# A change to a kernel

A Trainium2 kernel in Tile. Each change is traced through the code before it is run; then its result is given, and at the end why.

## The inputs

From the reference program:

~~~python
D_MODEL = 1024
BATCH = 1
SEQ = 512
DEPTH = 2
CTX_LEN = 256
GRID_W = 64
N_MIXERS = 3
N_MOD = 9
MACARON_WEIGHT = 0.5
D_FF = 256 * ((8 * D_MODEL // 3 + 255) // 256)
NORM_EPS = 1e-6
ROPE_THETA = 10000.0
Q_BLOCK = 128
DA_HEAD_DIM = 64
DA_HEADS = D_MODEL // (2 * DA_HEAD_DIM)
DA_WIDTH = DA_HEADS * 2 * DA_HEAD_DIM
HG_KEY = 128
HG_VAL = 128
HG_HEADS = D_MODEL // HG_VAL
HG_KW = HG_HEADS * HG_KEY
HG_VW = HG_HEADS * HG_VAL
HG_CHUNK = 64
GQA_HEAD_DIM = 128
GQA_Q_HEADS = D_MODEL // GQA_HEAD_DIM
GQA_KV_HEADS = GQA_Q_HEADS // 4
GQA_GROUP = GQA_Q_HEADS // GQA_KV_HEADS
GQA_Q_W = GQA_Q_HEADS * GQA_HEAD_DIM
GQA_KV_W = GQA_KV_HEADS * GQA_HEAD_DIM
N_DA = (DEPTH + N_MIXERS - 1) // N_MIXERS
N_HG = (DEPTH + N_MIXERS - 2) // N_MIXERS
N_GQA = (DEPTH + N_MIXERS - 3) // N_MIXERS
kernel_name = "hybrid_interleaved_dit_block"
_drawn_inputs = setup_inputs
def setup_inputs(seed: int = 0) -> dict:
    key = jax.random.key(seed)
    ks = jax.random.split(key, 24)
    def nrm(k, shape, scale):
        return scale * jax.random.normal(k, shape, jnp.float32)
    def gain(k, shape):
        return 1.0 + 0.02 * jax.random.normal(k, shape, jnp.float32)
    return {
        "x": nrm(ks[0], (BATCH, SEQ, D_MODEL), 1.0),
        "c": nrm(ks[1], (BATCH, D_MODEL), 1.0),
        "ctx": nrm(ks[2], (BATCH, CTX_LEN, D_MODEL), 1.0),
        "c_ctx": nrm(ks[3], (D_MODEL,), 1.0),
        "w_mod": nrm(ks[4], (DEPTH, D_MODEL, N_MOD * D_MODEL), 0.5 * D_MODEL ** -0.5),
        "b_mod": nrm(ks[5], (DEPTH, N_MOD * D_MODEL), 0.01),
        "norm_g": gain(ks[6], (DEPTH, 6, D_MODEL)),
        "ffn_w_in": nrm(ks[7], (DEPTH, 2, D_MODEL, 2 * D_FF), D_MODEL ** -0.5),
        "ffn_w_out": nrm(ks[8], (DEPTH, 2, D_FF, D_MODEL), D_FF ** -0.5),
        "da_w_qkv": nrm(ks[9], (N_DA, D_MODEL, 3 * DA_WIDTH), D_MODEL ** -0.5),
        "da_lambda": nrm(ks[10], (N_DA, 4, DA_HEAD_DIM), 0.1),
        "da_subln": gain(ks[11], (N_DA, 2 * DA_HEAD_DIM)),
        "da_w_o": nrm(ks[12], (N_DA, DA_WIDTH, D_MODEL), DA_WIDTH ** -0.5),
        "hg_w_in": nrm(ks[13], (N_HG, D_MODEL, 3 * HG_KW + 2 * HG_VW), D_MODEL ** -0.5),
        "hg_lower_bound": nrm(ks[14], (2, DEPTH, HG_KW), 0.5),
        "hg_norm": gain(ks[15], (N_HG, HG_VAL)),
        "hg_w_o": nrm(ks[16], (N_HG, HG_VW, D_MODEL), HG_VW ** -0.5),
        "gqa_w_qkv": nrm(ks[17], (N_GQA, D_MODEL, GQA_Q_W + 2 * GQA_KV_W), D_MODEL ** -0.5),
        "gqa_q_norm": gain(ks[18], (N_GQA, GQA_HEAD_DIM)),
        "gqa_k_norm": gain(ks[19], (N_GQA, GQA_HEAD_DIM)),
        "gqa_w_o": nrm(ks[20], (N_GQA, GQA_Q_W, D_MODEL), GQA_Q_W ** -0.5),
    }
def setup_inputs(seed=0):
    import zlib
    import numpy as np
    out = dict(_drawn_inputs(seed))
    spreads = {}
    factors = {'norm_g': 3.425, 'da_subln': 7.79, 'hg_lower_bound': 5.276, 'hg_norm': 8.0}
    for name, (base, spread) in spreads.items():
        noise = np.random.default_rng([zlib.crc32(name.encode()), seed]).standard_normal(out[name].shape)
        drawn = base * np.exp(spread * noise) if base else spread * noise
        out[name] = jnp.asarray(drawn.astype(out[name].dtype))
    for name, factor in factors.items():
        out[name] = (out[name] * factor).astype(out[name].dtype)
    return out
~~~

## The kernel

This version passes the check below. Parts that the changes do not touch are left out, as marked.

~~~python
import bisect
import math
from contextlib import ExitStack
from functools import partial
from itertools import chain
import concourse.bass as bass
import concourse.tile as tile
from concourse import mybir
from concourse._compat import with_exitstack
F32 = mybir.dt.float32
F32R = mybir.dt.float32r
U32 = mybir.dt.uint32
AF = mybir.ActivationFunctionType
ALU = mybir.AluOpType
AX = mybir.AxisListType
PSUM = bass.MemoryType.PSUM
DRAM = bass.MemoryType.DRAM
P = 128
D = 1024
KC = D // P
NLAT = 512
NCTX = 256
NTOK = NLAT + NCTX
LT = NLAT // P
CT = NCTX // P
NT = LT + CT
DFF = 2816
FC = DFF // P
EPS = 1e-6
HEADS = 8
TAIL = 5
NPAIR = HEADS // 2
LAM_INIT = 0.8 - 0.6 * math.exp(-0.3 * 0)
GROUPS = [(0, 1), (1, 3), (4, 3), (7, 3), (10, 3), (13, 3), (16, 3), (19, 3)]
@with_exitstack
def kernel_body(
    ctx: ExitStack,
    tc: tile.TileContext,
    x: bass.AP,
# ... lines 40 to 60 left out
):
    nc = tc.nc
    ctx.enter_context(tc.manual_schedule())
    def pool(name, bufs=1, space=None, side=None):
        kw = {}
        if space is not None:
            kw["space"] = space
        if side is not None:
            kw["side"] = side
        return tc.tile_pool(name=name, bufs=bufs, reuse_waits="tile", **kw)
    dram = ctx.enter_context(tc.tile_pool(name="dram", bufs=1, space=DRAM))
    per = ctx.enter_context(pool("per"))
    rawp = ctx.enter_context(pool("rawp", 3))
    hlp = ctx.enter_context(pool("hlp", 3))
    sm = ctx.enter_context(pool("sm", 4))
    cur = {}
    def tmp(shape, dtype=F32):
        return cur["tmp"].tile(shape, dtype, tag="tmp", name="tmp")
    mmp = ctx.enter_context(pool("ps_mm", 2, PSUM))
    tpp = ctx.enter_context(pool("ps_tp", 3, PSUM))
    gvp = ctx.enter_context(pool("ps_gv", 1, PSUM))
    def ps_mm(shape):
        return mmp.tile(shape, F32, tag="mm", name="mm")
    def ps_tp(shape):
        return tpp.tile(shape, F32, tag="tp", name="tp")
    def ps_gv(shape):
        return gvp.tile(shape, F32, tag="gv", name="gv")
    x_d = dram.tile([NT, P, D], F32, name="x_d")
    gg_d = [dram.tile([2, D], F32, name=f"gg_d{i}") for i in range(6)]
    on_d = [[dram.tile([P, NTOK], F32, name=f"on_d{l}_{h}") for h in range(HEADS)] for l in range(2)]
    st_d = {
        (p, w): dram.tile([4, 2, 2, 32, NTOK], F32, name=f"st_d{p}{w}") for p in range(NPAIR) for w in "qk"
    }
    ident = per.tile([P, P], F32, name="ident")
    ones = per.tile([P, 1], F32, name="ones")
    epsc = per.tile([P, 1], F32, name="epsc")
    halfc = per.tile([P, 1], F32, name="halfc")
    cs = per.tile([P, KC, 2], F32, name="cs")
    pick = per.tile([P, 2, 32], F32, name="pick")
    bm = per.tile([P, 2, 9, KC], F32, name="bm")
    ng = per.tile([P, 2, 6, KC], F32, name="ng")
    modF = per.tile([P, 2, 9, KC, 2], F32, name="modF")
    Af = per.tile([P, 6, KC, 2], F32, name="Af")
    GGf = per.tile([P, 6, 2, KC], F32, name="GGf")
    craw = sm.tile([P, KC, 2], F32, name="craw", bufs=1)
# ... lines 106 to 113 left out
    class Jobs:
        def __init__(self):
            self.jobs = []
            self.pos = {}
            self.loaded = 0
            self.done = 0
            self.raws = {}
            self.res = {}
            self.limit = 0
            self.load_limit = 1 << 30
            self.gates = {}
            self.open = {True}
            self.units = []
        def add(self, key, src, shape, use, gate=None, unit=False):
            self.pos[key] = len(self.jobs)
            if gate is not None:
                self.gates[len(self.jobs)] = gate
            if unit:
                self.units.append(len(self.jobs))
            self.jobs.append((key, src, shape, use))
        def load_to(self, n):
            while self.loaded < min(n, len(self.jobs), self.load_limit):
                key, src, shape, _ = self.jobs[self.loaded]
                r = rawp.tile(shape, F32, tag="raw", name="raw")
                nc.sync.dma_start(out=r, in_=src)
                self.raws[self.loaded] = r
                self.loaded += 1
        def upto(self, n):
            n = min(n, self.limit, len(self.jobs))
            while self.done < n and self.gates.get(self.done, True) in self.open:
                settle()
                self.load_to(self.done + 1)
                key, _, _, use = self.jobs[self.done]
                self.res[key] = use(self.raws.pop(self.done))
                self.done += 1
                if lows:
                    lows.append(partial(self.load_to, self.done + 3))
                else:
                    self.load_to(self.done + 3)
        def look(self, key, ahead):
            j = bisect.bisect_right(self.units, self.pos[key]) + ahead - 1
            self.upto(self.units[min(j, len(self.units) - 1)] + 1)
        def need(self, key, ahead=0):
            self.upto(self.pos[key] + 1)
            if ahead:
                self.look(key, ahead)
            settle()
            return self.res.pop(key)
    J = Jobs()
    lows = []
    defer = [False]
    def low(dst_lo, src, dst_hi):
        nc.vector.tensor_tensor(out=dst_lo, in0=src, in1=dst_hi.bitcast(F32), op=ALU.subtract)
    def settle():
        while lows:
            lows.pop(0)()
    def split(dst_hi, dst_lo, src, put_off=False):
        nc.scalar.copy(out=dst_hi, in_=src)
        if put_off:
            lows.append(partial(low, dst_lo, src, dst_hi))
        else:
            low(dst_lo, src, dst_hi)
    def conv_unit(raw):
        n = raw.shape
        hl = hlp.tile([P, 2] + list(n[1:]), F32R, tag="hl", name="hl")
        split(hl[:, 0], hl[:, 1], raw, defer[0])
        return hl
    def conv_wo(raw):
        hl = cur["wo"].tile([P, 2, D], F32R, tag="wo", name="wo")
        split(hl[:, 0], hl[:, 1], raw)
        return hl
    def conv_on(l, h):
        def use(raw):
            n = NTOK if l == 0 else NLAT
            o = cur["oT"][:, h] if h < TAIL else cur["fp"].tile([P, 2, NTOK], F32R, tag="a", name="oa", bufs=3)
            split(o[:, 0, :n], o[:, 1, :n], raw)
            return o
        return use
    class Mods:
        def __init__(self):
            self.steps = iter(())
            self.left = 0
            self.loaded = []
            self.queue = []
            self.now = 0
            self.credit = 0.0
            self.busy = False
            self.g = None
# ... lines 202 to 216 left out
        def load(self):
            if self.todo:
# ... lines 219 to 221 left out
                r = pl.tile([P, D], F32, tag=tag, name="mw", bufs={"mr": 2, "a": 3, "wo": 3}[tag])
# ... lines 223 to 246 left out
        def chunks(self):
            for (l, part) in self.parts:
                nm = 1 if l == 1 and part >= 5 else 2
                for h in range(2):
                    while self.busy:
                        yield False
                    acc = cur["fp"].tile([P, 2, 512], F32, tag="acc", name="acc", bufs=1)
# ... lines 254 to 271 left out
        def after(self, n, fn):
            self.queue.append((self.now + n, fn))
# ... lines 274 to 293 left out
        def evac(self, g):
            self.ge = tmp([P, 256])
            nc.vector.tensor_copy(self.ge, g[:, 0:256])
# ... lines 297 to 320 left out
        def gains(self, g, si):
            nc.tensor.transpose(g[0:16, 0:128], GGf[:, si].rearrange("p m c -> p (m c)"), ident)
            gt = sm.tile([16, P], F32, tag="gt", name="gt", bufs=1)
            nc.vector.tensor_copy(gt, g[0:16, 0:128])
            nc.gpsimd.dma_start(out=gg_d[si].rearrange("m (c p) -> (m c) p", p=P), in_=gt)
            self.g = None
        def pace(self, slots):
            self.credit = min(self.credit + self.left / max(slots, 1), 2.5)
            self.burst = 1
            while self.credit >= 1.0 and next(self.steps, False):
                self.credit -= 1.0
                self.burst += 1
        def due(self):
            self.now += 1
            ready = [f for n, f in self.queue if n <= self.now]
            self.queue = [e for e in self.queue if e[0] > self.now]
            for f in ready:
                f()
    M = Mods()
    def load_gg(si):
        g = []
        for m in range(2):
            g.append(cur["mr"].tile([P, D], F32, tag="mr", name="gg"))
            nc.gpsimd.dma_start(out=g[m], in_=gg_d[si][m:m + 1, :].to_broadcast([P, D]))
        return g
    def rstd_of(src, halves=False):
        junk = tmp([P, D])
        ms = sm.tile([P, 1], F32, tag="ms", name="ms")
        parts = [slice(0, 512), slice(512, D)] if halves else [slice(0, D)]
        for i, sl in enumerate(parts):
            acc = ms if i == 0 else sm.tile([P, 1], F32, tag="ms2", name="ms2", bufs=2)
# ... lines 352 to 354 left out
        r = sm.tile([P, 1], F32, tag="rs", name="rs")
# ... lines 356 to 359 left out
        def __init__(self):
            self.gen = None
            self.acc = 0.0
            self.every = 1.0
            self.now = 0.0
            self.due = []
        def later(self, delay, fn):
            self.due.append((self.now + delay, fn))
            self.due.sort(key=lambda e: e[0])
        def __call__(self, cost):
            self.now += cost
            while self.due and self.due[0][0] <= self.now:
                self.due.pop(0)[1]()
            self.acc += cost
            while self.acc >= self.every:
                self.acc -= self.every
                if self.gen is not None and next(self.gen, self) is self:
                    self.gen = None
        def finish(self):
            while self.due:
                self.due.pop(0)[1]()
            if self.gen is not None:
                for _ in self.gen:
                    pass
            self.gen = None
    class Events:
        def __init__(self, events, scale=1):
            self.events = sorted(((i * scale, f) for i, f in events), key=lambda e: e[0])
            self.n = 0
        def __call__(self, cost=None):
            self.n += 1
            while self.events and (cost is None or self.events[0][0] <= self.n):
                self.events.pop(0)[1]()
    class Boundary:
        def __init__(self, si, y, xt, gg, nxt, nt, last=False, spill=False):
            self.si, self.y, self.xt, self.gg, self.nxt, self.nt = si, y, xt, gg, nxt, nt
            self.last, self.spill = last, spill
            self.r = {}
            self.r2 = {}
            self.yg = {}
            self.hT = None
            self.units = 0
            self.rest = {}
            self.look = {}
        def stage_a(self, t):
            y = self.y
            self.r[t] = rstd_of(y[:, t], self.last and t == self.nt - 1)
            self.yg[t] = tmp([P, D])
            nc.vector.tensor_tensor(out=self.yg[t], in0=y[:, t], in1=self.gg[0 if t < LT else 1], op=ALU.mult)
        def stage_b(self, t):
            yg, xt = self.yg[t], self.xt
            halves = self.last and t == self.nt - 1
            for sl in [slice(0, 512), slice(512, D)] if halves else [slice(0, D)]:
                nc.vector.scalar_tensor_tensor(
                    out=xt[:, t, sl], in0=yg[:, sl], scalar=self.r[t], in1=xt[:, t, sl], op0=ALU.mult, op1=ALU.add)
                if self.last:
                    nc.sync.dma_start(out=out[t * P:(t + 1) * P, sl], in_=xt[:, t, sl])
        def stage_n(self, t):
            self.r2[t] = rstd_of(self.xt[:, t])
            if self.spill:
                nc.scalar.dma_start(out=x_d[t], in_=self.xt[:, t])
        def stage_c(self, t):
            nc.scalar.activation(out=self.y[:, t], in_=self.xt[:, t], func=AF.Copy, scale=self.r2[t])
        def tail(self, emit_tile, extra={}):
            n = self.nt
            A, Bs, N, C = self.stage_a, self.stage_b, self.stage_n, self.stage_c
            for t in range(n):
# ... lines 427 to 438 left out
                if end and n == NT:
                    ev += [(0, lambda: self.advance(1)), (5, lambda: self.advance(2))]
                emit_tile(t, Events(ev, 2 if end and self.last else 1), end and self.last)
            if self.last:
                Bs(n - 2)
# ... lines 444 to 460 left out
        def advance(self, n):
# ... lines 462 to 465 left out
            while self.units < min(n, 2 * self.nt):
                b, k2 = divmod(self.units, 4)
                self.units += 1
                m = 0 if b < 2 else 1
                c0 = b * 256
                tp = ps_tp([P, 2, 256])
                for kk in range(2):
                    k = 2 * k2 + kk
                    for j in range(2):
                        nc.tensor.transpose(tp[:, kk, j * P:(j + 1) * P], self.y[:, 2 * b + j, k * P:(k + 1) * P], ident)
                hf = tmp([P, 2, 256])
                for kk in range(2):
                    k = 2 * k2 + kk
                    nc.scalar.activation(
                        out=hf[:, kk], in_=tp[:, kk], func=AF.Identity,
                        scale=Af[:, self.nxt, k, m:m + 1], bias=modF[:, l, 3 * s, k, m:m + 1])
                hi = hT[:, 2 * k2:2 * k2 + 2, 0, c0:c0 + 256]
                nc.vector.tensor_copy(hi, hf)
                nc.vector.tensor_tensor(
                    out=hT[:, 2 * k2:2 * k2 + 2, 1, c0:c0 + 256], in0=hf, in1=hi.bitcast(F32), op=ALU.subtract)
        def stream(self, mm):
            self.advance(2)
            self.flush(-1)
            for j in range(2 * self.nt):
                self.advance(j + self.look.get(j, 3))
                mm(j // 4, (2 * (j % 4), 2 * (j % 4) + 1))
                self.flush(j)
        def flush(self, j):
            for f, t in self.rest.get(j, ()):
                f(t)
    def new_hT():
        return per.tile([P, KC, 2, NTOK], F32R, tag="hT", name="hT")
    PASSES = ((0, 0), (0, 1), (1, 0))
    def mm_k(ps_ap, w, mv, k, nk=KC):
        for i, (a, b) in enumerate(PASSES):
            nc.tensor.matmul(
                out=ps_ap, lhsT=w[a], rhs=mv[b],
                start=(k == 0 and i == 0), stop=(k == nk - 1 and i == 2))
    def proj_banks(blocks, tick=None):
        for k in range(KC):
            for i, (u, v) in enumerate(PASSES):
                for w, ps, hT, a, b in blocks:
                    nc.tensor.matmul(out=ps, lhsT=w[:, u, k], rhs=hT[:, k, v, a:b],
                                     start=(k == 0 and i == 0), stop=(k == KC - 1 and i == 2))
            if tick:
                tick(3 * sum(e[4] - e[3] for e in blocks) / 2400.0)
    def proj(w, hT, pt, a, b, tick=None):
        for k in range(KC):
            mm_k(pt, (w[:, 0, k], w[:, 1, k]), (hT[:, k, 0, a:b], hT[:, k, 1, a:b]), k)
            if tick:
                tick(3 * (b - a) / 2400.0)
    limits = {}
    def unit_src(ap, k=KC):
        return ap.rearrange("p (k f) -> p k f", k=k)
    def add_ffn(l, i):
        for c in range(FC):
            for gu in range(2):
                J.add(("w", l, i, c, gu), unit_src(w_in[l, i, c, gu]), [P, KC, P], conv_unit, unit=True)
            J.add(("wo", l, i, c), w_out[l, i, c * P:(c + 1) * P, :], [P, D], conv_wo,
                  gate=(l, i, [c0 for c0, n in GROUPS if c0 <= c < c0 + n][0]))
        limits["ffn", l, i] = len(J.jobs) + 3
    add_ffn(0, 0)
    for p in range(NPAIR):
        for w in range(2):
            for ab in range(2):
                J.add(("dqk", p, w, ab), unit_src(da_qk[p, w, ab]), [P, KC, P], conv_unit, unit=True)
        for kh in range(2):
            J.add(("dv", p, kh), unit_src(da_v[p, kh], 4), [P, 4, 256], conv_unit, unit=True)
    def add_o(l, tag, wsrc):
        n = NTOK if l == 0 else NLAT
        def on(h):
            J.add((tag + "on", h), on_d[l][h][:, :n], [P, n], conv_on(l, h))
        def wo(h):
            J.add((tag + "wo", h), wsrc[h * P:(h + 1) * P, :], [P, D], conv_unit if h < TAIL else conv_wo, unit=h < TAIL)
        for h in range(TAIL):
            on(h)
            wo(h)
        limits[tag + "o"] = len(J.jobs)
        for h in range(TAIL, HEADS):
            wo(h)
            on(h)
    limits["da"] = len(J.jobs)
    add_o(0, "d", da_wo)
    limits["dao2"] = len(J.jobs) + 3
    add_ffn(0, 1)
    add_ffn(1, 0)
    for h in range(HEADS):
        if h % 2 == 0:
            for kh in range(2):
                J.add(("hi", h // 2, kh), unit_src(hg_i[h // 2, kh], 4), [P, 4, 256], conv_unit, unit=True)
        for kd in range(4):
            J.add(("hw", h, kd), unit_src(hg_w[h, kd]), [P, KC, P], conv_unit, unit=True)
    limits["hg"] = len(J.jobs)
    add_o(1, "h", hg_wo)
    limits["hgo2"] = len(J.jobs) + 3
    add_ffn(1, 1)
    def out_tile(t, aT, wos, y, firstg, tick=None, small=False):
        n = len(aT)
        po = None if small else ps_mm([P, D])
        for half in ((0,), (1,)) if small else ((0, 1),):
            if small:
                po = ps_tp([P, 512])
            for ci in range(n):
                for pi, (u, v) in enumerate(PASSES):
                    for hh in half:
                        nc.tensor.matmul(
                            out=po if small else po[:, hh * 512:(hh + 1) * 512],
                            lhsT=aT[ci][:, u, t * P:(t + 1) * P],
                            rhs=wos[ci][:, v, hh * 512:(hh + 1) * 512],
                            start=(ci == 0 and pi == 0), stop=(ci == n - 1 and pi == 2))
                    if tick:
                        tick(0.214 * len(half))
            if isinstance(tick, Events) and half[-1] == 1:
                tick()
            sl = slice(half[0] * 512, (half[-1] + 1) * 512)
            dst = y[:, t, sl]
            src = po if small else po[:, sl]
            if firstg and small:
                nc.scalar.copy(out=dst, in_=src)
            elif firstg:
# ... lines 586 to 588 left out
    def ffn(l, i, fp, xt, B0, nt, nxt, mods, last=False, spill=False):
# ... lines 590 to 596 left out
        def halves(ap):
            return ap.rearrange("p (b c) -> p b c", b=2)[:, :, 0:NTOK // 2]
        def chunk(w, ps):
            if nt == LT:
                proj(w, hT, ps, 0, NLAT)
            else:
                proj_banks([(w, ps[:, b], hT, 384 * b, 384 * b + 384) for b in range(2)])
        def flat(ap, like):
            return ap[:, :width].rearrange("p (b c) -> p b c", b=2) if len(like.shape) == 3 else ap[:, :width]
        J.open.add((l, i, 0))
        for gi, (c0, gn) in enumerate(GROUPS):
            aT = []
            wos = []
            for c in range(c0, c0 + gn):
                pg = ps_mm([P, D])
                pu = None
                pgv = pg[:, :width] if c == 0 or nt == LT else halves(pg)
                if c == 0:
                    pu = ps_mm([P, D])
                    wg = J.need(("w", l, i, c, 0))
                    ws = []
                    def fetch(_):
                        ws.append(J.need(("w", l, i, c, 1)))
# ... lines 620 to 623 left out
                    def part(w, ps, b, ks):
                        sl = slice(256 * b, 256 * b + 256)
                        for k in ks:
                            mm_k(ps[:, sl], (w[:, 0, k], w[:, 1, k]), (B0.hT[:, k, 0, sl], B0.hT[:, k, 1, sl]), k)
                    late = []
                    def mm(b, ks):
                        part(wg, pg, b, ks)
                        if late:
                            part(ws[0], pu, *late.pop())
                        late.append((b, ks))
                        if b == 1 and ks[0] == 0 and mods:
                            M.start(mods, [(cur["mr"], "mr")] * 2)
                        if b == nt // 2 - 1 and ks[0] == 4:
                            J.look(("w", l, i, c, 1), 1)
                    B0.stream(mm)
                    part(ws[0], pu, *late.pop())
                    hT = B0.hT
                    y = y_tile()
# ... lines 642 to 666 left out
                a = fp.tile([P, 2, NTOK], F32R, tag="a", name="a", bufs=3)
# ... lines 668 to 676 left out
        B = Boundary(si, y, xt, gg, nxt, nt, last, spill)
        B.tail(lambda t, T, small: out_tile(t, aT, wos, y, False, T, small))
        return B
    def open_ffn(st, i):
        cur["tmp"] = st.enter_context(pool(f"tmp{i}", 4))
        cur["mr"] = st.enter_context(pool(f"mr{i}", 2))
        cur["wo"] = st.enter_context(pool(f"wo{i}", 3))
        cur["fp"] = st.enter_context(pool(f"ffn{i}"))
        return cur["fp"]
    def y_tile():
        return cur["y"].tile([P, NT, D], F32, tag="y", name="y")
    with ExitStack() as st:
# ... lines 689 to 691 left out
        xt = fp.tile([P, NT, D], F32, tag="x", name="xt")
        B0 = Boundary(None, y0, xt, None, 0, NT)
        def load_x(t):
            src = x[t * P:(t + 1) * P, :] if t < LT else xc[(t - LT) * P:(t - LT + 1) * P, :]
            nc.sync.dma_start(out=xt[:, t], in_=src)
# ... lines 697 to 702 left out
        N_, C_ = B0.stage_n, B0.stage_c
# ... lines 704 to 708 left out
        J.limit = limits["ffn", 0, 0]
# ... lines 710 to 714 left out
        B = ffn(0, 0, fp, xt, B0, NT, 1, [(0, q) for q in range(2, 8)], spill=True)
        first = (ps_mm([P, D]), ps_mm([P, D]))
        wu = [J.need(("dqk", 0, 0, ab)) for ab in range(2)]
        def part(ab, b, ks):
            sl = slice(256 * b, 256 * b + 256)
            for k in ks:
                mm_k(first[ab][:, sl], (wu[ab][:, 0, k], wu[ab][:, 1, k]), (B.hT[:, k, 0, sl], B.hT[:, k, 1, sl]), k)
        late = []
        def mm_first(b, ks):
            part(0, b, ks)
            if late:
                part(1, *late.pop())
            late.append((b, ks))
# ... lines 728 to 730 left out
    def o_groups(tag, groups, ykey, nt, tick):
        y = cur[ykey]
        got = {}
        def fetch(h):
            got[h] = (J.need((tag + "on", h)), J.need((tag + "wo", h)))
        for h in groups[0]:
            fetch(h)
        for gi, hs in enumerate(groups):
            aT = [got[h][0] for h in hs]
            wos = [got[h][1] for h in hs]
            nxt = list(groups[gi + 1]) if gi + 1 < len(groups) else []
            room = 3 - len(hs)
            for t in range(nt):
                out_tile(t, aT, wos, y, gi == 0, tick, True)
                if nxt and room and t % 2 == 0:
                    fetch(nxt.pop(0))
                    room -= 1
                if t == nt - 1:
                    for h in nxt:
                        fetch(h)
                yield
    lamN = per.tile([P, 1], F32, name="lamN")
    sub8 = per.tile([P, 1], F32, name="sub8")
    lbv = per.tile([P, 2, HEADS], F32, name="lbv")
    oml = per.tile([P, 2, HEADS], F32, name="oml")
    hgn = per.tile([P, 1], F32, name="hgn")
    y_st = ExitStack()
    with ExitStack() as st:
        dp = st.enter_context(pool("da"))
        pst = ExitStack()
        pp = pst.enter_context(pool("dproj"))
        J.limit = limits["da"]
        J.load_limit = limits["do"]
        CSt = pp.tile([P, 2, NLAT], F32, name="CSt")
        nc.sync.dma_start(out=CSt, in_=rope_cs)
        lp = pp.tile([P, 4, 64], F32, tag="ra", name="lp")
# ... lines 767 to 769 left out
        lb = pp.tile([P, 2, 2, HEADS], F32, tag="rb", name="lb")
        nc.sync.dma_start(out=lb, in_=hg_lb)
        lq = sm.tile([P, 2, 64], F32, tag="gt", name="lq", bufs=1)
        lv = lp.rearrange("p (a two) b -> p a two b", two=2)
        nc.vector.tensor_tensor(out=lq, in0=lv[:, :, 0], in1=lv[:, :, 1], op=ALU.mult)
        ls = sm.tile([P, 2], F32, tag="ls", name="ls", bufs=1)
        nc.vector.reduce_sum(out=ls, in_=lq, axis=AX.X)
        le = sm.tile([P, 2], F32, tag="le", name="le", bufs=1)
# ... lines 778 to 781 left out
        lm = sm.tile([P, 2, HEADS], F32, tag="lm", name="lm", bufs=1)
# ... lines 783 to 794 left out
        def ld(p, hh, half, c, src):
            nc.sync.dma_start(out=stk[p, hh][64 * half:64 * half + 64, c].bitcast(F32), in_=src.rearrange("a i t -> (a i) t"))
        def stack_q(p, hh):
            stk[p, hh] = dp.tile([P, 5, NTOK], F32R, tag="stk", name="stk", bufs=2)
            for m in range(2):
                for v in range(2):
                    ld(p, hh, v ^ m, m, st_d[p, "q"][2 * hh + m, v])
        def stack_k(p, hh):
            for m in range(2):
                for dup in range(2):
                    ld(p, hh, dup, 2 + m, st_d[p, "k"][2 * hh + m, 0])
                ld(p, hh, m, 4, st_d[p, "k"][2 * hh + m, 1])
        def work():
            if fin and next(fin[0], 1) == 1:
                fin.pop(0)
        def drain():
            J.load_limit = 1 << 30
            J.load_to(J.done + 3)
            while fin:
                work()
                yield
                yield
        def attn(p, vh):
            items = [(hh, t) for hh in range(2) for t in range(NT)]
            state = {}
            aTs = {}
            s0s = {}
            def scores_softmax(hh, t):
                n = NTOK if t < LT else NCTX
                st_ = stk[p, hh]
                if t == 0:
                    s0s[hh] = sm.tile([P, NT], F32, tag="s0", name="s0", bufs=3)
                s1 = sm.tile([P, 1], F32, tag="s1", name="s1")
                nms = []
                scs = [ps_mm([P, D]) for _ in range(2)]
                cols = ([(slice(0, NLAT), slice(0, NLAT))] if t < LT else []) + [(slice(n - NCTX, n), slice(NLAT, NTOK))]
                for m in range(2):
                    for o, i in cols:
                        nc.tensor.matmul(out=scs[m][:, o], lhsT=st_[:, m, t * P:(t + 1) * P], rhs=st_[:, 2 + m, i],
                                         start=True, stop=False)
                for o, i in cols:
                    for m in range(2):
                        r = slice(64 * m, 64 * m + 64)
                        nc.tensor.matmul(out=scs[m][:, o], lhsT=st_[r, m, t * P:(t + 1) * P], rhs=st_[r, 4, i],
                                         start=False, stop=True)
                for m in range(2):
                    nm = sm.tile([P, 1], F32, tag="nm", name="nm")
                    nc.vector.tensor_reduce(out=nm, in_=scs[m][:, :n], axis=AX.X, op=ALU.max, negate=True)
                    nms.append(nm)
                pts = []
                for m in range(2):
                    pt = dp.tile([P, NTOK], F32, tag=f"p{m}", name="pt", bufs=2 - m)
                    nc.scalar.activation(out=pt[:, :n], in_=scs[m][:, :n], func=AF.Exp, bias=nms[m],
                                         accum_out=s0s[hh][:, t:t + 1] if m == 0 else s1)
                    pts.append(pt)
                state[hh, t] = (pts, s1, n)
            def combine(hh, t):
                pts, s1, n = state[hh, t]
                rc = sm.tile([P, 1], F32, tag="rc", name="rc")
                nc.vector.reciprocal(out=rc, in_=s1)
                c1 = sm.tile([P, 1], F32, tag="c1", name="c1")
                nc.vector.scalar_tensor_tensor(out=c1, in0=rc, scalar=s0s[hh][:, t:t + 1], in1=lamN, op0=ALU.mult, op1=ALU.mult)
                nc.vector.scalar_tensor_tensor(
                    out=pts[0][:, :n], in0=pts[1][:, :n], scalar=c1, in1=pts[0][:, :n], op0=ALU.mult, op1=ALU.add)
            def transp(hh, t):
                pts, _, n = state.pop((hh, t))
                nk = n // P
                if t % 2 == 0:
                    aTs[hh, t // 2] = dp.tile([P, NT, 2, 256], F32R, tag="aT", name="aT", bufs=2)
# ... lines 864 to 866 left out
                parts = []
                for k0 in range(0, nk, step):
                    tp = ps_tp([P, step, P])
                    for kk in range(step):
                        nc.tensor.transpose(tp[:, kk], pts[0][:, (k0 + kk) * P:(k0 + kk + 1) * P], ident)
                    hi = aT[:, k0:k0 + step, 0, c:c + P]
                    nc.scalar.copy(out=hi, in_=tp)
                    parts.append((aT[:, k0:k0 + step, 1, c:c + P], tp, hi.bitcast(F32)))
                for o, i0, i1 in parts:
                    nc.vector.tensor_tensor(out=o, in0=i0, in1=i1, op=ALU.subtract)
            ofs = {}
            def av(hh, b):
                aT = aTs.pop((hh, b))
                ot = gv[:, 0]
                ks = list(range(NT)) if b < 2 else [LT, LT + 1]
                for n_, kk in enumerate(ks):
                    for i_, (u, v) in enumerate(PASSES):
                        nc.tensor.matmul(
                            out=ot, lhsT=vh[hh][:, kk, u], rhs=aT[:, n_, v],
                            start=(n_ == 0 and i_ == 0), stop=(n_ == len(ks) - 1 and i_ == 2))
                if b == 0:
                    ofs[hh] = dp.tile([P, NTOK], F32, tag="of", name="of", bufs=2)
                nc.scalar.copy(out=ofs[hh][:, b * 256:b * 256 + 256], in_=ot)
            def finish(hh):
                of = ofs.pop(hh)
                s0 = s0s.pop(hh)
                r = sm.tile([P, NT], F32, tag="r2", name="r2", bufs=2)
                e = sm.tile([P, NT], F32, tag="e2", name="e2", bufs=2)
                nc.vector.scalar_tensor_tensor(out=e, in0=s0, scalar=EPS, in1=s0, op0=ALU.mult, op1=ALU.mult)
                sq = dp.tile([P, NTOK], F32, tag="sq", name="sq", bufs=1)
                nc.scalar.activation(out=sq, in_=of, func=AF.Square)
                yield
                ot = gv[:, 1]
                for j in range(NT):
                    nc.tensor.matmul(out=ot[:, j:j + 1], lhsT=sq[:, j * P:(j + 1) * P], rhs=ones, start=True, stop=True)
                nc.vector.scalar_tensor_tensor(out=r, in0=ot[:, 0:NT], scalar=1.0 / P, in1=e, op0=ALU.mult, op1=ALU.add)
                nc.gpsimd.tensor_tensor(out=r, in0=r, in1=halfc.to_broadcast([P, NT]), op=ALU.pow)
                yield
                for j0 in range(0, NT, 2):
                    for j in range(2):
                        nc.tensor.matmul(out=ot[:, j * P:(j + 1) * P], lhsT=r[:, j0 + j:j0 + j + 1].to_broadcast([P, P]),
                                         rhs=ident, start=True, stop=True)
                    sl = slice(j0 * P, (j0 + 2) * P)
                    nc.vector.scalar_tensor_tensor(out=of[:, sl], in0=of[:, sl], scalar=sub8, in1=ot, op0=ALU.mult, op1=ALU.mult)
                    if j0 < NT - 2:
                        yield
                nc.gpsimd.dma_start(out=on_d[0][2 * p + hh], in_=of)
            n = len(items)
            for idx in range(n + 2):
                if idx < n:
                    scores_softmax(*items[idx])
                if avs:
                    h2, b2 = avs.pop()
                    av(h2, b2)
                    if b2 == 2:
# ... lines 922 to 927 left out
                if 1 <= idx <= n:
                    h1, t1 = items[idx - 1]
                    transp(h1, t1)
                    if t1 % 2 == 1:
                        avs.append((h1, t1 // 2))
                yield
                if idx < n:
                    combine(*items[idx])
                if splits:
                    defer[0] = True
                    splits.pop(0)()
                    defer[0] = False
                work()
                yield
        def need_spread(key, ahead):
            u = J.need(key)
            for i in range(ahead):
                if T.gen is None:
                    T.later(1.0 + 3.0 * i, lambda i=i: J.look(key, i + 1))
                else:
                    splits.append(lambda i=i: J.look(key, i + 1))
            return u
        avs = []
        fin = []
        splits = []
        gv = ps_gv([P, 2, 256])
        T = Ticker()
        for p in range(NPAIR):
            T.every = 45.5 / 42
            for wi, w in enumerate("qk"):
                qs = 0.125 if w == "q" else 1.0
                rot = {}
                def rotate(ab, src, rot=rot, qs=qs):
                    dst = rot[ab] = pp.tile([P, 2, NLAT], F32, tag="ra" if ab == 0 else "rb", name="rot")
                    for j in range(2):
                        nc.vector.scalar_tensor_tensor(out=dst[:, j], in0=src, scalar=qs, in1=CSt[:, j ^ ab],
                                                       op0=ALU.mult, op1=ALU.mult)
                    if ab:
                        for j in range(2):
                            nc.vector.tensor_tensor(out=rot[0][:, j], in0=rot[0][:, j], in1=dst[:, j],
                                                    op=ALU.add if j else ALU.subtract)
                def plain(ab, src, rot=rot, qs=qs):
                    if ab == 0:
                        rot["cx"] = pp.tile([P, 2, NCTX], F32, tag="cx", name="cx")
                    nc.scalar.activation(out=rot["cx"][:, ab], in_=src, func=AF.Copy, scale=qs)
                def highs(rot=rot):
                    hl = rot["hl"] = pp.tile([P, 2, 2, NTOK], F32R, tag="qkhl", name="qkhl")
                    nc.scalar.copy(out=hl[:, 0, :, NLAT:], in_=rot["cx"])
                    nc.scalar.copy(out=hl[:, 0, :, 0:NLAT], in_=rot[0])
                def stored(rot=rot, w=w, p=p):
                    hl = rot["hl"]
                    low(hl[:, 1, :, NLAT:], rot["cx"], hl[:, 0, :, NLAT:])
                    low(hl[:, 1, :, 0:NLAT], rot[0], hl[:, 0, :, 0:NLAT])
                    for j in range(4):
                        nc.sync.dma_start(out=st_d[p, w][j].rearrange("v a i t -> i (v a) t"),
                                          in_=hl[32 * j:32 * j + 32].rearrange("p v a t -> p (v a) t").bitcast(F32))
                    if w == "k":
                        stack_k(p, 0)
                    else:
                        T.later(7.0, partial(stack_q, p, 0))
                for ab in range(2):
                    if p == 0 and wi == 0:
                        plain(ab, first[ab][:, NLAT:NTOK])
                        rotate(ab, first[ab][:, 0:NLAT])
                        continue
                    u = need_spread(("dqk", p, wi, ab), 2)
                    for (a0, a1) in ((0, NLAT), (NLAT, NTOK)):
                        pl = ps_tp([P, 512])
                        proj(u, hT, pl[:, 0:a1 - a0], a0, a1, T)
                        if a0 == 0:
                            rotate(ab, pl)
                        else:
                            plain(ab, pl[:, 0:NCTX])
                T.later(1.2, highs)
                T.later(2.4, stored)
            vh = [dp.tile([P, NT, 2, P], F32R, tag="vh", name="vh", bufs=3) for _ in range(2)]
            wv = [J.need(("dv", p, 0)), need_spread(("dv", p, 1), 1)]
            for t2_ in range(NT // 2):
                pv = ps_tp([P, 2, 256])
                for tt in range(2):
                    t = 2 * t2_ + tt
                    for k in range(KC):
                        wk = wv[k // 4][:, :, k % 4]
                        for i_, (a, b) in enumerate(PASSES):
                            nc.tensor.matmul(out=pv[:, tt], lhsT=hT[:, k, a, t * P:(t + 1) * P], rhs=wk[:, b],
                                             start=(k == 0 and i_ == 0), stop=(k == KC - 1 and i_ == 2))
                        T(0.32)
                sl = slice(2 * t2_, 2 * t2_ + 2)
                for hh in range(2):
                    nc.scalar.copy(out=vh[hh][:, sl, 0], in_=pv[:, :, hh * P:(hh + 1) * P])
                def vlow(vh=vh, sl=sl, pv=pv):
                    for hh in range(2):
                        low(vh[hh][:, sl, 1], pv[:, :, hh * P:(hh + 1) * P], vh[hh][:, sl, 0])
                T.later(0.1, vlow)
            T.finish()
            if p == 0:
                T.acc = -4.0
            T.gen = chain(attn(p, vh), drain()) if p == NPAIR - 1 else attn(p, vh)
        pst.close()
        cur["y"] = y_st.enter_context(pool("y1", 1, side="right"))
        y = y_tile()
        cur["yo"] = y
        cur["oT"] = new_hT()
        J.limit = limits["do"]
        T.every = 34.0 / 56
        outs = o_groups("d", [(0,), (1, 2), (3, 4)], "yo", NT, T)
        while T.gen is not None and next(outs, outs) is not outs:
            pass
        T.finish()
    def mixer_tail(l, tag, si, nt, nxt, fp, xp, outs):
        J.load_limit = 1 << 30
        J.limit = limits[("da", "hg")[l] + "o2"]
        wos = []
        aT = []
        for h in range(TAIL, HEADS):
            wos.append(J.need((tag + "wo", h)))
            next(outs, None)
            if h == HEADS - 1:
                for _ in outs:
                    pass
            aT.append(J.need((tag + "on", h)))
            next(outs, None)
        gg = load_gg(si)
        for t in range(nt):
            nc.sync.dma_start(out=xp[:, t], in_=x_d[t])
        B = Boundary(si, cur["yo"], xp, gg, nxt, nt)
        first = J.pos["w", l, 1, 0, 0]
        extra = {1: [(5, lambda: J.upto(first + 1))], 2: [(5, lambda: J.upto(first + 2))]}
        B.tail(lambda t, T, small: out_tile(t, aT, wos, cur["yo"], False, T, small), extra)
        return B
    with ExitStack() as st:
        fp = open_ffn(st, 1)
        xp = fp.tile([P, NT, D], F32, tag="x", name="xp")
        B = mixer_tail(0, "d", 1, NT, 2, fp, xp, outs)
        J.limit = limits["ffn", 0, 1]
        B = ffn(0, 1, fp, xp, B, NT, 3, [(0, 8)] + [(1, q) for q in range(0, 3)])
        J.limit = limits["ffn", 1, 0]
        B = ffn(1, 0, fp, xp, B, NT, 4, [(1, q) for q in range(3, 9)], spill=True)
        vfirst = (ps_mm([P, 4, 256]), ps_mm([P, 4, 256]))
        wv = [J.need(("hi", 0, 0)), J.need(("hi", 0, 1))]
        def part(j, b, ks):
            t = 2 * b + j
            for k in ks:
                mm_k(vfirst[j][:, b], (B.hT[:, k, 0, t * P:(t + 1) * P], B.hT[:, k, 1, t * P:(t + 1) * P]),
                     (wv[k // 4][:, 0, k % 4], wv[k // 4][:, 1, k % 4]), k)
        B.stream(mm_first)
        part(1, *late.pop())
        hT = B.hT
    y_st.close()
    y_st = ExitStack()
    with ExitStack() as st:
        hp = st.enter_context(pool("hg"))
        J.limit = limits["hg"]
        J.load_limit = limits["ho"]
        mk = hp.tile([P, 7, P], U32, name="mk")
        nc.sync.dma_start(out=mk, in_=lmask)
        def blk(ap, L):
            return ap.rearrange("p (n two l) -> p n two l", two=2, l=L)
        def scan(h, F, Kt, qv, gs, v2):
            hh = h % 2
            Qt = hp.tile([P, 2, NLAT], F32, tag="Qt", name="Qt", bufs=1)
            kd = hp.tile([P, NLAT], F32, tag="kd", name="kd", bufs=1)
# ... lines 1090 to 1092 left out
            diag = hp.tile([P, LT, P], F32, tag="att", name="att", bufs=1)
            packs = {}
            def pack(lev):
                L = 1 << (lev - 1)
                Kp = hp.tile([P, NLAT], F32, tag="Kp", name="Kp", bufs=2)
                Qp = hp.tile([P, NLAT], F32, tag="Qp", name="Qp", bufs=2)
                for d in range(2):
                    nc.scalar.copy(out=blk(Kp, L)[:, :, d], in_=blk(Kt[:, d, 0:NLAT], L)[:, :, d])
                    nc.scalar.copy(out=blk(Qp, L)[:, :, 1 - d], in_=blk(Qt[:, d], L)[:, :, 1 - d])
                packs[lev] = (Kp, Qp)
            Ts = [F]
            def muls(lev):
                L = 1 << (lev - 1)
                T = Ts[-1]
                for d in range(2):
                    Td = T[:, d].rearrange("p (n two o) -> p n two o", two=2, o=1)
                    nq, nk = NLAT // (2 * L), NTOK // (2 * L)
                    nc.vector.tensor_tensor(
                        out=blk(Qt[:, d], L)[:, :, 1 - d], in0=blk(Qt[:, d], L)[:, :, 1 - d],
# ... lines 1112 to 1117 left out
                Tn = hp.tile([P, 2, nk], F32, tag=f"T{lev % 2}", name="Tn", bufs=1)
# ... lines 1119 to 1124 left out
            yield
            lv = ps_mm([P, LT, P])
            for i in range(LT):
                nc.tensor.matmul(out=lv[:, i], lhsT=kd[:, i * P:(i + 1) * P], rhs=qv[:, i * P:(i + 1) * P],
                                 start=True, stop=True)
            nc.scalar.copy(out=diag, in_=lv)
            for lev in range(1, 8):
                Kp, Qp = packs.pop(lev)
                lv = ps_mm([P, LT, P])
                for i in range(LT):
                    nc.tensor.matmul(out=lv[:, i], lhsT=Kp[:, i * P:(i + 1) * P], rhs=Qp[:, i * P:(i + 1) * P],
                                     start=True, stop=True)
                if lev <= 6:
                    muls(lev + 1)
# ... lines 1139 to 1141 left out
            kt_ = hp.tile([P, 10, P], F32, tag="kt_", name="kt_", bufs=1)
            S = hp.tile([P, 2, LT, P], F32, tag="S", name="S", bufs=1)
# ... lines 1144 to 1180 left out
            of = hp.tile([P, NLAT], F32, tag="of", name="of", bufs=1)
            nc.scalar.copy(out=of, in_=ot)
            sq = hp.tile([P, NLAT], F32, tag="sq", name="sq", bufs=1)
# ... lines 1184 to 1191 left out
            r = sm.tile([P, LT], F32, tag="r4", name="r4")
# ... lines 1193 to 1204 left out
        T = Ticker()
        v2 = None
        for h in range(HEADS):
            T.every = (29.0 + (15 if h % 2 == 0 else 0)) / 17
            if h % 2 == 0:
                v2n = hp.tile([P, NT, 256], F32, tag="v2", name="v2", bufs=2)
# ... lines 1211 to 1226 left out
            F = hp.tile([P, 2, NTOK], F32, tag="F", name="F", bufs=2)
            Kt = hp.tile([P, 2, NTOK], F32, tag="Kt", name="Kt", bufs=2)
            qv = hp.tile([P, NLAT], F32, tag="qv", name="qv", bufs=2)
            gs = hp.tile([P, NLAT], F32, tag="gs", name="gs", bufs=2)
# ... lines 1231 to 1254 left out
        J.limit = limits["ho"]
        T.every = 0.8
# ... lines 1257 to 1260 left out
    with ExitStack() as st:
        fp = open_ffn(st, 2)
        xp = fp.tile([P, NT, D], F32, tag="x", name="xp")
        B = mixer_tail(1, "h", 4, LT, 5, fp, xp, outs)
        J.limit = limits["ffn", 1, 1]
        ffn(1, 1, fp, xp, B, LT, None, [], last=True)
    y_st.close()
def _layout(inputs):
# ... lines 1269 to 1296 left out
    col = np.tile(np.arange(64, dtype=np.float32), NLAT // 64)
    ang = np.concatenate([r[:, None] * inv, col[:, None] * inv], axis=-1).astype(np.float32)
    co = np.tile(np.cos(ang.astype(np.float64)).astype(np.float32).T, (4, 1))
    si = np.tile(np.sin(ang.astype(np.float64)).astype(np.float32).T, (4, 1))
# ... lines 1301 to 1308 left out
_INS = ["x", "xc", "cT", "w_mod", "bmT", "ngT", "w_in", "w_out", "da_qk", "da_v", "da_lam", "da_sub", "da_wo",
        "hg_w", "hg_i", "hg_lb", "hg_ng", "hg_wo", "rope_cs", "eye", "lmask"]
def kernel(**inputs):
# ... lines 1312 to 1319 left out
    for name in _INS:
        arr = lay[name]
        arrays[f"in_{name}_dram"] = arr
        args.append(nc.dram_tensor(f"in_{name}_dram", arr.shape, _mybir.dt.from_np(arr.dtype), kind="ExternalInput").ap())
    o = nc.dram_tensor("out_0_dram", (NLAT, D), _mybir.dt.from_np(_np.dtype("float32")), kind="ExternalOutput").ap()
# ... lines 1325 to 1329 left out
~~~

## The check

Each version is built for the chip and then run in the instruction-level simulator with its race detector on. The run must end, and the outputs must be finite and agree with the reference within bounds. A version can fail by a data race, a semaphore race, a deadlock, NaN or inf, wrong values, a read of memory that it has not written, or a refusal by the build. The simulator fills memory that was never written with NaN and refuses most reads of bytes that still belong to an earlier tile. Tile gives a tile its slot at its first write; tiles of one tag take their slots in the order in which the code first writes them, while other ready work may be reordered; a deadlock over slots is found when the kernel is built.

## Change 1, to the kernel above

~~~diff
--- before.py
+++ after.py
@@ -76,13 +76,22 @@
     cur = {}
     def tmp(shape, dtype=F32):
         return cur["tmp"].tile(shape, dtype, tag="tmp", name="tmp")
-    mmp = ctx.enter_context(pool("ps_mm", 2, PSUM))
-    tpp = ctx.enter_context(pool("ps_tp", 3, PSUM))
     gvp = ctx.enter_context(pool("ps_gv", 1, PSUM))
+    banks = {}
+    def deal(key, **bufs):
+        if "stack" in banks:
+            banks.pop("stack").close()
+        st = banks["stack"] = ExitStack()
+        for tag, n in bufs.items():
+            banks[tag] = st.enter_context(pool(f"ps_{tag}{key}", n, PSUM))
+    ctx.callback(lambda: banks.pop("stack").close())
+    deal(0, mm=2, tp=3)
     def ps_mm(shape):
-        return mmp.tile(shape, F32, tag="mm", name="mm")
+        return banks["mm"].tile(shape, F32, tag="mm", name="mm")
+    def ps_sc(shape):
+        return banks["sc"].tile(shape, F32, tag="sc", name="sc")
     def ps_tp(shape):
-        return tpp.tile(shape, F32, tag="tp", name="tp")
+        return banks["tp"].tile(shape, F32, tag="tp", name="tp")
     def ps_gv(shape):
         return gvp.tile(shape, F32, tag="gv", name="gv")
     x_d = dram.tile([NT, P, D], F32, name="x_d")
@@ -538,8 +547,8 @@
         def wo(h):
             J.add((tag + "wo", h), wsrc[h * P:(h + 1) * P, :], [P, D], conv_unit if h < TAIL else conv_wo, unit=h < TAIL)
         for h in range(TAIL):
+            wo(h)
             on(h)
-            wo(h)
         limits[tag + "o"] = len(J.jobs)
         for h in range(TAIL, HEADS):
             wo(h)
@@ -826,17 +835,23 @@
                     s0s[hh] = sm.tile([P, NT], F32, tag="s0", name="s0", bufs=3)
                 s1 = sm.tile([P, 1], F32, tag="s1", name="s1")
                 nms = []
-                scs = [ps_mm([P, D]) for _ in range(2)]
-                cols = ([(slice(0, NLAT), slice(0, NLAT))] if t < LT else []) + [(slice(n - NCTX, n), slice(NLAT, NTOK))]
-                for m in range(2):
-                    for o, i in cols:
-                        nc.tensor.matmul(out=scs[m][:, o], lhsT=st_[:, m, t * P:(t + 1) * P], rhs=st_[:, 2 + m, i],
-                                         start=True, stop=False)
-                for o, i in cols:
-                    for m in range(2):
-                        r = slice(64 * m, 64 * m + 64)
-                        nc.tensor.matmul(out=scs[m][:, o], lhsT=st_[r, m, t * P:(t + 1) * P], rhs=st_[r, 4, i],
-                                         start=False, stop=True)
+                sc = ps_sc([P, 2 * NTOK])
+                base = NTOK - n
+                scs = [sc[:, 0:n], sc[:, NTOK:NTOK + n]]
+                def product(m, keys, low_keys):
+                    r = slice(64 * m, 64 * m + 64) if low_keys else slice(0, P)
+                    nc.tensor.matmul(out=scs[m][:, keys.start - base:keys.stop - base],
+                                     lhsT=st_[r, m, t * P:(t + 1) * P], rhs=st_[r, 4 if low_keys else 2 + m, keys],
+                                     start=not low_keys, stop=low_keys)
+                k0, k1, k2 = [slice(a_, b_) for a_, b_ in ((0, NLAT), (NLAT, NTOK), (0, NCTX))]
+                if t < LT:
+                    k3 = slice(NCTX, NTOK)
+                    for m, k, lo_ in ((0, k0, 0), (1, k3, 0), (0, k1, 0), (0, k0, 1), (1, k3, 1), (0, k1, 1),
+                                      (1, k2, 0), (1, k2, 1)):
+                        product(m, k, bool(lo_))
+                else:
+                    for m, lo_ in ((0, 0), (1, 0), (0, 1), (1, 1)):
+                        product(m, k1, bool(lo_))
                 for m in range(2):
                     nm = sm.tile([P, 1], F32, tag="nm", name="nm")
                     nc.vector.tensor_reduce(out=nm, in_=scs[m][:, :n], axis=AX.X, op=ALU.max, negate=True)
@@ -877,7 +892,7 @@
             ofs = {}
             def av(hh, b):
                 aT = aTs.pop((hh, b))
-                ot = gv[:, 0]
+                ot = ps_gv([P, 256])
                 ks = list(range(NT)) if b < 2 else [LT, LT + 1]
                 for n_, kk in enumerate(ks):
                     for i_, (u, v) in enumerate(PASSES):
@@ -896,13 +911,14 @@
                 sq = dp.tile([P, NTOK], F32, tag="sq", name="sq", bufs=1)
                 nc.scalar.activation(out=sq, in_=of, func=AF.Square)
                 yield
-                ot = gv[:, 1]
+                ot = ps_tp([P, NT])
                 for j in range(NT):
                     nc.tensor.matmul(out=ot[:, j:j + 1], lhsT=sq[:, j * P:(j + 1) * P], rhs=ones, start=True, stop=True)
                 nc.vector.scalar_tensor_tensor(out=r, in0=ot[:, 0:NT], scalar=1.0 / P, in1=e, op0=ALU.mult, op1=ALU.add)
                 nc.gpsimd.tensor_tensor(out=r, in0=r, in1=halfc.to_broadcast([P, NT]), op=ALU.pow)
                 yield
                 for j0 in range(0, NT, 2):
+                    ot = ps_tp([P, 256])
                     for j in range(2):
                         nc.tensor.matmul(out=ot[:, j * P:(j + 1) * P], lhsT=r[:, j0 + j:j0 + j + 1].to_broadcast([P, P]),
                                          rhs=ident, start=True, stop=True)
@@ -950,10 +966,11 @@
         avs = []
         fin = []
         splits = []
-        gv = ps_gv([P, 2, 256])
         T = Ticker()
         for p in range(NPAIR):
             T.every = 45.5 / 42
+            if p == NPAIR - 1:
+                J.limit += 1
             for wi, w in enumerate("qk"):
                 qs = 0.125 if w == "q" else 1.0
                 rot = {}
@@ -990,6 +1007,8 @@
                         plain(ab, first[ab][:, NLAT:NTOK])
                         rotate(ab, first[ab][:, 0:NLAT])
                         continue
+                    if p == 0 and ab == 0:
+                        deal(1, sc=1, tp=4)
                     u = need_spread(("dqk", p, wi, ab), 2)
                     for (a0, a1) in ((0, NLAT), (NLAT, NTOK)):
                         pl = ps_tp([P, 512])
@@ -1029,11 +1048,13 @@
         cur["yo"] = y
         cur["oT"] = new_hT()
         J.limit = limits["do"]
-        T.every = 34.0 / 56
+        T.every = 38.0 / 56
+        T(T.every)
         outs = o_groups("d", [(0,), (1, 2), (3, 4)], "yo", NT, T)
         while T.gen is not None and next(outs, outs) is not outs:
             pass
         T.finish()
+        deal(2, mm=2, tp=3)
     def mixer_tail(l, tag, si, nt, nxt, fp, xp, outs):
         J.load_limit = 1 << 30
         J.limit = limits[("da", "hg")[l] + "o2"]
~~~

### Trace

1. The hunks in order.
- H1: `gvp` is opened first. `deal` closes the current PSUM pools and opens new ones. `deal(0, mm=2, tp=3)`; new `ps_sc`.
- H2: `add_o` queues `wo(h)` before `on(h)` for h < TAIL, in both layers; tags `raw`, `hl`.
- H3: scores go into one tile `sc` [P, 1536], with new key slices and a new matmul order.
- H4: `av` takes a fresh `ps_gv([P, 256])` per call.
- H5: `finish` takes `ps_tp([P, NT])` and `ps_tp([P, 256])`.
- H6: `gv` is removed; `J.limit += 1` at p = 3.
- H7: `deal(1, sc=1, tp=4)`.
- H8: new `T.every`, one extra tick, `deal(2, mm=2, tp=3)`.

2. Bank count. Deal 0 and deal 2: mm is 2 × 4096 B = 4 banks, tp 3, gv 1, total 8. Deal 1: sc is 1536 × 4 = 6144 B = 3 banks, tp 4, gv 1, total 8. Both fit. `ps_gv([P, 256])` is 1 KiB, inside one bank.

3. H7 position. `if p == 0 and ab == 0` sits after the `continue` for wi = 0, so it fires once, at p = 0, wi = 1, ab = 0. Do any old tiles outlive the close? `first[ab]` is read by `plain` and `rotate` at wi = 0, before it. The delayed `highs` and `stored` read only SBUF tiles `rot` and `hl`. `T.gen` is None until the end of p = 0, so the first `ps_sc` comes after `deal(1)`. No printed attention code calls `ps_mm` now. Lines 922 to 927 are left out.

4. H3, t < LT: n = 768, base = 0. Map 0 occupies sc columns 0:768 and map 1 columns 768:1536. Banks are b0 = 0:512, b1 = 512:1024, b2 = 1024:1536.
- k0 (m0): 0:512, in b0.
- k3 = 256:768 (m1): 1024:1536, in b2, 512 wide.
- k1 (m0): 512:768, in b1.
- k2 (m1): 768:1024, in b1.

Each output stays within one bank and is at most 512 wide. Map 0 covers keys k0 + k1 and map 1 covers k2 + k3, so all 768 keys are written.

5. Written-bits in b1. The Trainium skill, "PSUM — Partial Sum Buffer", states that a first matmul clears the bits of the whole bank over the quadrants it writes. The order in b1 is (0,k1,0) start, (0,k1,1) add, (1,k2,0) start, (1,k2,1) add. The first group is closed before the second start, and the clear leaves data intact. b0 and b2 hold one group each. The sums are right.

6. t ≥ LT: n = 256, base = 512. m0 writes sc 0:256 (b0) and m1 writes 768:1024 (b1). The two groups are in separate banks, and the keys 512:768 match the old `slice(NLAT, NTOK)`.

7. Row tiles. The low products use 64 rows: m0 reads partitions 0:64, m1 reads 64:128. The same skill page states that different row tiles may not write one bank at the same time, and that software must keep them apart. Tile gives two TensorE instructions queue order only. The low writes for t < LT are:
- #4: rows 0:64 into b0.
- #5: rows 64:128 into b2.
- #6: rows 0:64 into b1.
- #8: rows 64:128 into b1.

The neighbours #4/#5 and #5/#6 are in different banks. #6 and #8 are two different row tiles writing b1 on all four quadrants. Before the change each map had its own tile, so this pair is new.

8. What stands between #6 and #8? Only #7, a full 128-row matmul into b1. The Trainium skill, "TensorE: Matmul & The Clock Gate", states that matmuls start and end in program order and that different row groups run concurrently. It also states that the drain of one matmul overlaps the fill of the next. #7 uses every row group and streams 256 columns, longer than the roughly 128-cycle drain, so physically #6 is probably finished when #8 writes. No wait line orders them, however. The pairs #6/#7 and #7/#8 also mix a 64-row tile with a 128-row tile back to back in b1. That mix of sizes is within a single accumulation group for #7/#8, but for #6/#7 it crosses two groups. The skill does not say whether an intervening full matmul counts as synchronisation. The suspicion stays open.

9. ScalarE and VectorE on b1. `tensor_reduce` of m1 reads b1 and b2, while `Exp` of m0 reads b0 and b1. Both are in the single tile `sc`, where Tile serialises same-bank pairs of two engines. The next item's matmuls wait for the release of the one sc slot, and its readers are written earlier in `scores_softmax`, so there is no cycle.

10. H4 and H5. Each `ps_gv` and `ps_tp` tile is written and read with no `yield` in between. `ot[:, j:j+1]` for j = 0..5 is fully written before `ot[:, 0:NT]` is read, and both 128-column halves are written before `in1=ot`. For tp with 4 slots: a projection tile is open across ticks, and one `pv` may await `vlow`. `vlow` fires at the first `T(0.32)` of the next tile, before the generator step. `transp` holds `nk/step` tiles until its subtracts, and `step` is left out. Tp has gained one slot, and `finish` never holds a tile across a step.

11. H2 and H6, limits. `J.load_limit = limits["do"]` allows loads up to head 4. In DA, `J.limit` is `limits["da"]`, and loads run to done + 3.
- Before: limit L, so loads reach index L+2, which is on0, wo0, on1.
- After, at p = 3: the limit is L+1, and `look(dv31, 1)` converts job L = wo0. Loads then run to index L+3, which is on0, wo1, on1.

`on_d[0][0]` and `[1]` come from attn(0), completed during p = 1. `conv_on` does not run before `cur["oT"]` exists, because job L is `wo0`. The `hl` slots hold wv0, wv1 and wo0, which is 3 of 3.

12. Groups in `o_groups`. `need(on h)` now converts wo h first, and both results are popped. Group (0,) has room 2, so h1 and h2 are fetched, giving 3 `hl` tiles. Group (1,2) has room 1, so h3 is fetched at t = 0 and h4 at t = 5, after the last reader of h1. The prefetch after on4 goes to done + 3 but is capped by `load_limit` until `drain`. The `raw` prefetch stays at 3. In HG the lookahead loads wo0, on0, wo1 instead of on0, wo0, on1, so fewer heads are read early.

13. H8. `outs` may be unfinished at `deal(2)`. Its `yield` follows a complete `out_tile`, so no PSUM tile is open, and `ps_tp` looks up `banks` at call time. `T.finish()` exhausts attn and `drain` before the deal. HG's `ps_mm` finds the deal-2 pool.

14. Weighing. The main open item is bank b1 of `sc`, written by row tile 0:64 (#6) and row tile 64:128 (#8) with no semaphore between them. Its cover is the line `(1, k2, 0), (1, k2, 1)`, which places the full-array matmul between the two row tiles. Every directly adjacent pair of 64-row products goes to a different bank. A bank conflict is possible but not certain, and a build-time slot deadlock through the unseen `step` ranks below it. The forecast is a pass, with the b1 write as the riskiest new access.

Verdict before the run: it passes the check (chance of passing: 62 in 100).

### Result

The version failed with a data race.

~~~text
PsumBankConflict: PSUM bank conflict (core 0): PE WRITE(sc_5237) and the earlier PE WRITE(sc_5237) both use PSUM bank 2, partitions 0-31, and nothing orders them: the earlier instruction is PE instruction #3640 and engine PE is only synchronized with PE instructions through #3466. PSUM collision: two Tensor Engine matmuls from different row tiles (stationary operands at SBUF partitions 0 and 64, tiling mode 64x128) write the same PSUM bank quadrant (partitions 0-127 and 0-127) without ordering. The PE array runs different row tiles of one tiling mode concurrently; on trn2 this is NRT error 1004 (PSUM_COLLISION) at 4 or more fp32 columns per matmul and silently wrong sums at 1-2 columns.
Prior Instruction I-5243 :  PE Matmult out=[dt.float32@sc_5237_set+512:[[1536, 128], [1, 256]]] in=[dt.float32r@stk_4973_set+3584:[[3840, 64], [1, 256]], dt.float32r@stk_4973_set:[[3840, 64], [1, 128]]] start_tensor_calc=False stop_tensor_calc=True tile_size=(64, 128) tile_position=(0, 0) 
Current Instruction I-5245 :  PE Matmult out=[dt.float32@sc_5237_set+768:[[1536, 128], [1, 256]]] in=[dt.float32r@stk_4973_set+248832:[[3840, 64], [1, 256]], dt.float32r@stk_4973_set+246528:[[3840, 64], [1, 128]]] start_tensor_calc=False stop_tensor_calc=True tile_size=(64, 128) tile_position=(64, 0)  update:S[PE_49]+=32
~~~

## Trying a fix

Steps 7, 8 and 14 named this pair: I-5243 is #6 at sc+512 and I-5245 is #8 at sc+768, both in PSUM bank 2. #7 orders nothing. A repair needs a cross-engine wait between them; map 0's maximum supplies one while keeping three banks.

~~~diff
--- before.py
+++ after.py
@@ -847,6 +847,5 @@
                 if t < LT:
                     k3 = slice(NCTX, NTOK)
-                    for m, k, lo_ in ((0, k0, 0), (1, k3, 0), (0, k1, 0), (0, k0, 1), (1, k3, 1), (0, k1, 1),
-                                      (1, k2, 0), (1, k2, 1)):
+                    for m, k, lo_ in ((0, k0, 0), (1, k3, 0), (0, k1, 0), (0, k0, 1), (1, k3, 1), (0, k1, 1)):
                         product(m, k, bool(lo_))
                 else:
@@ -854,4 +853,7 @@
                         product(m, k1, bool(lo_))
                 for m in range(2):
+                    if m == 1 and t < LT:
+                        product(1, k2, False)
+                        product(1, k2, True)
                     nm = sm.tile([P, 1], F32, tag="nm", name="nm")
                     nc.vector.tensor_reduce(out=nm, in_=scs[m][:, :n], axis=AX.X, op=ALU.max, negate=True)
~~~

Map 0's tensor_reduce waits for #6, and #7 waits for that reduce because both use b1, so #8 follows #6 through a semaphore chain. This rests on Tile ordering disjoint columns of one bank between engines. The two sums, the three banks and the four nm slots stay as they were, and no wait points backwards. The run stopped in attention, so a later race or wrong value could still be hidden; that is the larger risk. Chance of passing: 80 in 100.

The patched version passed the check.

The run confirms an ordered chain: the reduce follows #6 and the last two products follow the reduce, so the patch cures the fault; it was not run on a chip. "#7 orders nothing" is shown for the check only. "A repair needs a cross-engine wait" is too wide: an explicit drain between them, or a tile of its own for each map, would also separate the writes. The patch keeps one three-bank `sc` and `tp=4`. It gives up the unbroken run of eight products: #7 and #8 now wait for map 0's maximum. No other printed place shows the same slip.

## Why change 1 failed

The rule that decides the case is in the Trainium skill, "PSUM — Partial Sum Buffer": different row tiles may not write one bank at once, and software must synchronise them. Before the change, `scs = [ps_mm([P, D]) for _ in range(2)]` gave each row tile its own tile and banks. Such a collision is a hardware error on trn2; whether the full matmul in between separates these two writes on a chip was not run.

The trace in hindsight. Steps 7 and 8 found the exact pair, and step 8 noted "No wait line orders them". Step 14 then went wrong: "Its cover is the line `(1, k2, 0), (1, k2, 1)`". It leaned on the timing estimate "physically #6 is probably finished" and took an intervening matmul for synchronisation. The rule cited in step 7 demands ordering by software and makes no exception for writes that are not adjacent. The printed tuple gives the pair queue order only, on every item with t < LT, so the forecast should have been a failure by a PSUM bank conflict.

Step 11's "completed during p = 1" is likely false for `on_d[0][1]`. The last `av` of a pair comes at the final `idx`, and `finish` needs five steps, so its store likely falls in p = 2. That is still before the load at p = 3. This rests partly on left-out lines 922 to 927.

The slot deadlock ranked second did not occur: both the failing version and the patched version were built.

To carry over. When accumulators are packed into one PSUM tile, list for each bank every row tile that writes it. Two different row tiles of one tiling mode that write the same quadrant of one bank need a semaphore wait or an explicit drain between them, or separate PSUM tiles; a matmul placed between them is not an ordering that the check accepts.
